# A change to a kernel

A Trainium2 kernel in raw Bass. Each change is traced through the code before it is run; then its result is given, and at the end why.

## The inputs

From the reference program:

~~~python
D_MODEL = 1024
BATCH = 1
SEQ = 512
DEPTH = 1
DEC_BATCH = 1
DEC_SEQ = 1024
PAST_LEN = 128
N_MEM = 256
GRID_W = 64
HEAD_DIM = 64
D_MIX = D_MODEL
D_SGU = D_MIX // 2
SGU_HEADS = D_SGU // HEAD_DIM
D_NA = D_MIX - D_SGU
NA_HEADS = D_NA // HEAD_DIM
D_IN = 2 * D_SGU + 3 * D_NA
CHUNK = 128
NA_KH_MAX = 8
NA_KW = 16
NA_QCOLS = 16
NA_KCOLS = 2 * NA_KW
N_COL_BLOCKS = GRID_W // NA_QCOLS
XA_HEADS = 4
XA_HEAD_DIM = 128
D_XA = XA_HEADS * XA_HEAD_DIM
N_GROUPS = 4
EXPERTS_PER_GROUP = 8
N_EXPERTS = N_GROUPS * EXPERTS_PER_GROUP
TOP_K_IN_GROUP = 2
D_EXPERT = 128
EPS = 1e-6
kernel_name = 'hymba_gmlp_natten_hmoe_encoder'
_drawn_inputs = setup_inputs
def setup_inputs(seed: int = 0) -> dict:
    key = jax.random.key(seed)
    ks = jax.random.split(key, 32)
    nrm = lambda k, shape, s: jax.random.normal(k, shape, jnp.float32) * s
    gain = lambda k, shape: 1.0 + 0.02 * jax.random.normal(k, shape, jnp.float32)
    L = DEPTH
    return {
        'x_prompt': nrm(ks[0], (BATCH, SEQ, D_MODEL), 1.0),
        'x_sample': nrm(ks[1], (DEC_BATCH, DEC_SEQ, D_MODEL), 1.0),
        'mem_prompt': nrm(ks[2], (BATCH, N_MEM, D_MODEL), 1.0),
        'mem_sample': nrm(ks[3], (DEC_BATCH, N_MEM, D_MODEL), 1.0),
        'g_mix': gain(ks[4], (L, D_MODEL)),
        'w_in': nrm(ks[5], (L, D_MODEL, D_IN), D_MODEL ** -0.5),
        'g_sgu_v': gain(ks[6], (L, D_SGU)),
        'sgu_w': nrm(ks[7], (L, SGU_HEADS, CHUNK, CHUNK), CHUNK ** -0.5),
        'sgu_b': 1.0 + nrm(ks[8], (L, SGU_HEADS, CHUNK), 0.02),
        'na_rpb': nrm(ks[9], (L, NA_HEADS, 2 * NA_KH_MAX - 1, 2 * NA_KW - 1), 0.1),
        'g_out_a': gain(ks[10], (L, D_SGU)),
        'g_out_b': gain(ks[11], (L, D_NA)),
        'w_out': nrm(ks[12], (L, D_MIX, D_MODEL), D_MIX ** -0.5),
        'g_xattn': gain(ks[13], (L, D_MODEL)),
        'g_mem': gain(ks[14], (L, D_MODEL)),
        'w_xq': nrm(ks[15], (L, D_MODEL, D_XA), D_MODEL ** -0.5),
        'w_xkv': nrm(ks[16], (L, D_MODEL, 2 * D_XA), D_MODEL ** -0.5),
        'w_xo': nrm(ks[17], (L, D_XA, D_MODEL), D_XA ** -0.5),
        'g_moe': gain(ks[18], (L, D_MODEL)),
        'w_router_group': nrm(ks[19], (L, D_MODEL, N_GROUPS), D_MODEL ** -0.5),
        'w_router_expert': nrm(ks[20], (L, D_MODEL, N_EXPERTS), D_MODEL ** -0.5),
        'w_exp_gate': nrm(ks[21], (L, N_EXPERTS, D_MODEL, D_EXPERT), D_MODEL ** -0.5),
        'w_exp_up': nrm(ks[22], (L, N_EXPERTS, D_MODEL, D_EXPERT), D_MODEL ** -0.5),
        'w_exp_down': nrm(ks[23], (L, N_EXPERTS, D_EXPERT, D_MODEL), D_EXPERT ** -0.5),
        'g_final': gain(ks[24], (D_MODEL,)),
    }
def setup_inputs(seed=0):
    import zlib
    import numpy as np
    out = dict(_drawn_inputs(seed))
    spreads = {}
    factors = {'g_sgu_v': 3.302,
     'sgu_b': 3.382,
     'g_out_a': 2.897,
     'g_out_b': 2.825,
     'g_xattn': 8.0,
     'g_mem': 5.429,
     'g_final': 8.114,
     'g_moe': 8.0}
    for name, (base, spread) in spreads.items():
        noise = np.random.default_rng([zlib.crc32(name.encode()), seed]).standard_normal(out[name].shape)
        drawn = base * np.exp(spread * noise) if base else spread * noise
        out[name] = __import__('jax').numpy.asarray(drawn.astype(out[name].dtype))
    for name, factor in factors.items():
        out[name] = (out[name] * factor).astype(out[name].dtype)
    return out
~~~

## The kernel

This version passes the check below. Parts that the changes do not touch are left out, as marked.

~~~python
import concourse.bass as bass
from concourse import mybir
from contextlib import ExitStack
F32 = mybir.dt.float32
F32R = mybir.dt.float32r
I32 = mybir.dt.int32
ALU = mybir.AluOpType
ACT = mybir.ActivationFunctionType
AX = mybir.AxisListType.X
P = 128
D = 1024
KT = D // P
SEQ_P, SEQ_S = 512, 1024
T = SEQ_P + SEQ_S
NT = T // P
CH = 512
NCH = T // CH
N_MEM = 256
HALF = 512
NH = 8
HD = 64
NPAIR = NH // 2
GW = 64
KC = 32
QC = 16
QROWS = 4
GTOK = QROWS * GW
NKG = T // GTOK
KREL = 12
XH = 4
NG, EPG = 4, 8
NE = NG * EPG
FE = 128
EPS = 1e-6
MASKED = -1.0e30
NA_SCALE = HD ** -0.5
XA_SCALE = P ** -0.5
NA_GROUPS = [((0, 1), 4, False), ((0, 1), 0, False),
             ((2, 3), 4, False), ((2, 3, 4), 0, True), ((3, 4, 5), 0, True), ((4, 5), 0, False)]
COL_START = [0, 8, 24, 32]
NOVER = (2 * T + NE * (P - 1)) // P - NE
NOVER += 4 - NOVER % 4
NBLK = NE + NOVER
TG = 4
RING = 6
W_RING = 10
OVER_SLOTS = (2, 6, 8, 9, 0, 1)
AHEAD = 6
EARLY = 4
# ... lines 50 to 56 stand in the diff
    with ctx:
        def sem(name):
            return ctx.enter_context(nc.semaphore(name))
        def pair(name):
            return [sem(f"{name}_{j}") for j in range(2)]
        used = [0]
        def at(kb, *shape, dt=F32):
            used[0] += 1
            base = nc.sbuf_base + (-nc.sbuf_base) % 32
            return nc.alloc_sbuf_tensor_at(f"at_{kb}_{used[0]}".replace(".", "_"), [P, *shape], dt, offset=base + int(kb * 1024))[:]
        bank = [ctx.enter_context(nc.psum_tensor(f"bank{i}", [P, 512], F32)) for i in range(8)]
        def dram(name, shape, dt=F32):
            return nc.dram_tensor(name, shape, dt, kind="Internal").ap()
        y_mix = dram("y_mix", [T, 2 * HALF])
        v_att = dram("v_att", [T, HALF])
        rpb_pad = dram("rpb_pad", [NH * 15, 96])
        xn_moe = dram("xn_moe", [T, D])
        y_tok = dram("y_tok", [N_EARLY + 2 * T, D])
        h_kept = dram("h_kept", [T, D])
        xT_hi_all, xT_lo_all = dram("xT_hi_all", [P, KT, T]), dram("xT_lo_all", [P, KT, T])
        ident = at(192, P)
        small = at(192.5, 224)
        g_mix, g_xattn, g_mem, g_out = (small[:, 8 * n:8 * n + 8] for n in range(4))
        sgu_b = small[:, 40:48]
        neg_half = small[:, 48:49]
        eps = small[:, 49:50]
        ms = small[:, 64:96]
        ms_eps = small[:, 96:128]
        rs = small[:, 128:160]
        na_st = small[:, 160:192]
        xa_st = small[:, 192:224]
        w_uvv = [at(16 * n, KT, HALF) for n in range(3)]
        x_in = [at(144 + 4 * j, D) for j in range(2)]
        w_uvv_lo = [at(16 * n, KT, HALF, dt=F32R) for n in range(3)]
        w_uvv_hi = [at(96 + 16 * n, KT, HALF, dt=F32R) for n in range(3)]
        x_hi = [at(152 + 4 * j, KT, P, dt=F32R) for j in range(2)]
        x_T = [at(160 + 4 * j, KT, P) for j in range(2)]
        x_lo = [at(160 + 4 * j, KT, P, dt=F32R) for j in range(2)]
        v_g, v_n, u_g, mixed, y_a = (at(168 + 2 * n, HALF) for n in range(5))
        y_an = [at(178 + 2 * j, HALF) for j in range(2)]
        v_st = [at(182 + 2 * j, HALF) for j in range(2)]
        sq_junk = at(186, HALF)
        x_junk0, x_junk = at(168, D), at(188, D)
        sgu_nat = at(188, NH, P)
        sgu_wT = at(194, NH, P)
        gv_row = at(198, HALF)
        na_bias = [at(kb, 2, 2, KREL, KC) for kb in (108, 96, 120, 108)]
        na_bias_row = [at(kb + 6, 2, 2, KREL, KC) for kb in (108, 96, 120, 108)]
        w_qk = [at(132 + 4 * j, KT, P) for j in range(2)]
        w_qk_hi = [at(kb, KT, P, dt=F32R) for kb in (140, 194)]
        w_qk_lo = [at(132 + 4 * j, KT, P, dt=F32R) for j in range(2)]
        xT_hi = [at(kb, KT, CH, dt=F32R) for kb in (48, 80, 16)]
        xT_lo = [at(kb, KT, CH, dt=F32R) for kb in (64, 32, 0)]
        bias_src = at(200, 3, 15, KC)
# ... lines 111 to 119 left out
        w_out_hi = [at(kb, KT, HALF, dt=F32R) for kb in (80, 168)]
# ... lines 121 to 124 left out
        y_hi = [at(kb, KT, P, dt=F32R) for kb in (202, 104)]
        y_lo = [at(116 + 4 * j, KT, P, dt=F32R) for j in range(2)]
        yb_junk = at(200, HALF)
        mem_in = [at(kb, D) for kb in (108, 112, 184, 188)]
        mem_junk = at(152, D)
        mem_T = [at(kb, KT, N_MEM) for kb in (160, 108)]
        mem_lo = [at(kb, KT, N_MEM, dt=F32R) for kb in (160, 108)]
        mem_hi = [at(kb, KT, N_MEM, dt=F32R) for kb in (152, 194)]
        w_xk, w_xv = at(128, KT, HALF), at(48, KT, HALF)
        w_xk_lo, w_xv_lo = at(128, KT, HALF, dt=F32R), at(48, KT, HALF, dt=F32R)
        w_xk_hi = [at(kb, KT, P, dt=F32R) for kb in (124, 144, 148, 72)]
# ... lines 136 to 138 left out
        hs = [at(kb, D) for kb in (104, 76, 124, 72)]
        w_xq, w_xq_lo = at(128, KT, HALF), at(128, KT, HALF, dt=F32R)
        w_xq_hi = [at(kb, KT, P, dt=F32R) for kb in (124, 144, 148, 72)]
# ... lines 142 to 144 left out
        h_T = [[at(kb, KT // 2, CH) for kb in kbs] for kbs in H_T_KB]
        h_lo = [[at(kb, KT // 2, CH, dt=F32R) for kb in kbs] for kbs in H_T_KB]
        h_hi = [at(kb, KT, CH, dt=F32R) for kb in (168, 48)]
        q_x = [at(kb, XH, CH) for kb in (152, 160, 194)]
        p_x = [at(108 + 2 * n, 2, N_MEM) for n in range(4)]
        pT_x = at(48, XH, 2, CH)
        o_hi, o_lo = at(128, XH, CH, dt=F32R), at(136, XH, CH, dt=F32R)
        gm_row = at(188, D)
        r_T = [at(144 + 4 * j, KT, P) for j in range(2)]
        w_rt = at(202, KT, NG + NE)
        logit = at(203.25, NT, NG + NE)
        gate = at(205, 2, NT)
        rank_of, first_of = at(205.25, 2, NT), at(205.375, 2, NT)
        slot_src = at(205.5, NBLK, dt=I32)
        slot_dst = at(206.5, NBLK, dt=I32)
        second = at(206.75, NBLK)
        over_e = at(205.75, NOVER, dt=I32)
        over_n = at(206.25, 1, dt=I32)
        chosen_e = at(152, NT, NE)
        so_far = at(153.5, NT + 1, NE)
        one = [at(kb, 2, TG, NE) for kb in (155.25, 164.25)]
        sel = at(156.25, TG, NE)
        one_rank = at(156.75, 2, TG, NE)
        in_place = [at(158 + 2 * k, TG, P, dt=F32R) for k in range(2)]
        in_block = at(162, 2, TG, NE, dt=F32R)
        rs8 = [at(163 + 0.125 * n, TG, EPG) for n in range(8)]
        rs1 = [at(164 + 0.03125 * n, TG) for n in range(8)]
        gates = [at(187.75 + 0.0625 * n, NT) for n in range(4)]
        r11 = at(168, NE, NT - 1)
        r23 = at(170, NOVER, NE)
        over_one, over_at_one = at(168, NT, NE), at(169.5, NT, NE)
        over_e_sums = [at(173 + 0.125 * n, NE) for n in range(4)]
        over_f = at(173.5, NOVER)
        rank_i, place_i = (at(kb, 2, NT, dt=I32) for kb in (174, 174.125))
        over_small = [at(174.25 + 0.125 * n, 2, NT) for n in range(5)]
        over_place = [at(188 + 2 * n, TG, P, dt=F32R) for n in range(2)]
        over_block = [at(175 + 0.5 * n, TG, NOVER, dt=F32R) for n in range(2)]
        iota_e = at(193.375, NE)
        iota_b = at(193.5, NOVER)
        iota_j = at(193.625, NT - 1)
        first_g = at(193.6875, NG)
        first_e = at(193.75, EPG)
        token = at(193.8125, 2, 2 * NT)[:, :, 0:NT]
        before = at(184.25, P)
        ones = at(184.75, P)
        iota_p = at(187, P)
        iota_blk = at(187.5, NBLK)
        slots_kb = [48, 60, 108, 0, 12, 24, 84, 36, 72, 96]
        w_gu = [at(kb, 2, KT, FE) for kb in slots_kb]
        w_gu_lo = [at(kb, 2, KT, FE, dt=F32R) for kb in slots_kb]
        w_dn = [at(kb + 8, D) for kb in slots_kb]
        w_gu_hi = [at(kb, 2, KT, FE, dt=F32R) for kb in (194, 160)]
        x_g = [at(120 + 4 * j, D) for j in range(RING)]
        x_gT = [at(144 + 4 * j, KT, P) for j in range(2)]
        x_gT_hi = [at(144 + 4 * j, KT, P, dt=F32R) for j in range(2)]
        x_gT_lo = [at(152 + 4 * j, KT, P, dt=F32R) for j in range(2)]
        y_st = [at(176 + 4 * j, D) for j in range(2)]
        silu_g = [at(184 + 0.5 * j, FE) for j in range(2)]
        e_out = [at(185 + 0.5 * j, FE) for j in range(2)]
        act_T = [at(186 + 0.5 * j, P) for j in range(2)]
# ... lines 205 to 211 stand in the diff
        w_in_here = [pair(f"w_in_here_{n}") for n in range(3)]
        g_mix_here = sem("g_mix_here")
        xT_stored, xT_here = pair("xT_stored"), [sem(f"xT_here_{n}") for n in range(NCH)]
        consts_here = sem("consts_here")
        sgu_w_gv_here = sem("sgu_w_gv_here")
        x_here = pair("x_here")
        w_qk_here = w_in_here[1]
        bias_here = sem("bias_here")
        vals_here = [sem(f"vals_here_{part}") for part in range(3)]
        v_stored, ya_stored = pair("v_stored"), pair("ya_stored")
        na_stored = pair("na_stored")
        pool_made, fill_made = (sem(n) for n in ("pool_made", "fill_made"))
        MADE_CONST, MADE_BIAS, MADE_LAST_BIAS, MADE_ROUTE = 4, 8, 9, 22
        x_sq, x_rs, xs_ready, xt_done = (pair(n) for n in ("x_sq", "x_rs", "xs_ready", "xt_done"))
        x_eps = sem("x_eps")
        xf_evac = sem("xf_evac")
        g_sgu_t, sgu_evac = sem("g_sgu_t"), sem("sgu_evac")
        v_done, u_done, v_gelu, u_gelu, v_sq, v_rs, vn_ready, mix_done, mix_bias, ya_mul, ya_sq, vya_eps, ya_rs, yan_ready = (
            sem(n) for n in ("v_done", "u_done", "v_gelu", "u_gelu", "v_sq", "v_rs", "vn_ready", "mix_done",
                             "mix_bias", "ya_mul", "ya_sq", "vya_eps", "ya_rs", "yan_ready"))
        att_done, att_copied = sem("att_done"), sem("att_copied")
        chunk2_done, qk_done, qk_evac_v, qk_evac_s = sem("chunk2_done"), pair("qk_done"), pair("qk_evac_v"), pair("qk_evac_s")
        hi_made, lo_made = sem("hi_made"), sem("lo_made")
        s_done, s_biased, p_exp, s_rcp = (sem(n) for n in ("s_done", "s_biased", "p_exp", "s_rcp"))
        pt_done, pt_evac_s, pt_evac_v, o_done, o_evac = (
            sem(n) for n in ("pt_done", "pt_evac_s", "pt_evac_v", "o_done", "o_evac"))
        w_out_here, w_kv_xo_here, w_xq_rt_here = (sem(n) for n in ("w_out_here", "w_kv_xo_here", "w_xq_rt_here"))
        rows_here, xr_here = pair("rows_here"), pair("xr_here")
        yb_ready, yt_done = pair("yb_ready"), pair("yt_done")
        yT_evac, wo_done, h_added = sem("yT_evac"), sem("wo_done"), pair("h_added")
        mem_here = sem("mem_here")
        n_sq, n_eps, n_rs, n_ready, nt_done, nt_evac = (sem(n) for n in ("n_sq", "n_eps", "n_rs", "n_ready", "nt_done", "nt_evac"))
        xn_stored = [sem(f"xn_stored_{n}") for n in range(4)]
        h_moved = sem("h_moved")
        mm_done, mm_evac = sem("mm_done"), sem("mm_evac")
        sx_done, sx_max, sx_neg, px_exp, sx_rcp, px_ready, ptx_done, ptx_evac = (
            sem(n) for n in ("sx_done", "sx_max", "sx_neg", "px_exp", "sx_rcp", "px_ready", "ptx_done", "ptx_evac"))
        route, route_exp, exp_done, chosen, count_done, slot_ready = (
            sem(n) for n in ("route", "route_exp", "exp_done", "chosen", "count_done", "slot_ready"))
        slots_done, table_ready = (
            sem(n) for n in ("slots_done", "table_ready"))
        w_e_here = [sem(f"w_e_here_{n}") for n in range(W_RING)]
        xg_here = [sem(f"xg_here_{n}") for n in range(RING)]
        xgt_done, xg_hi, xg_lo, gu_done, e_silu, e_act, act_turned, act_evac, y_done, y_evac_s, y_evac_v = (
            sem(n) for n in ("xgt_done", "xg_hi", "xg_lo", "gu_done", "e_silu", "e_act", "act_turned", "act_evac",
                             "y_done", "y_evac_s", "y_evac_v"))
        y_sent = pair("y_sent")
        f_add, f_out = sem("f_add"), sem("f_out")
        yg_here, out_sent = [*rows_here, *(sem(f"yg_here_{n}") for n in range(2, AHEAD))], sem("out_sent")
        patch_here = [*x_here, *xT_stored]
        sum_done = wo_done
        y_filled = mem_here
        def patch_count(t):
            return (16 * (NT // 2 - 1) if t % 4 < 2 else 32 * NT // 2) + 32
        def added_count(t):
            return 2 * len(BY_PE) + 2 * (BY_DVE.index(t) + 1)
        def n_final(t):
            return FINAL_ORDER.index(t)
        def with_halves(t):
            return n_final(t) + 1 + len([u for u in BY_PE if n_final(u) <= n_final(t)])
        def y_landed(eng, t):
            eng.wait_ge(yg_here[t % AHEAD], yg_count(t))
            if 0 < t < EARLY:
                eng.wait_ge(patch_here[t % 4], patch_count(t))
# ... lines 276 to 499 left out
        def _(sp):
# ... lines 501 to 665 left out
            for k in range(2):
                for row in (N_EARLY + k * T, k * EARLY * P):
                    sp.dma_start(y_tok[row:row + EARLY * P], a["x_prompt"][0][0:EARLY * P]).then_inc(y_filled, 16)
            for t in range(2 * TPC):
                keep_rows(t)
            sp.wait_ge(mm_done, n_groups["o", NCH - 1, XH - 1] + 1)
            for e in range(3):
                load_expert(e)
            sp.wait_ge(h_moved, 16 * 2 * TPC)
            sp.wait_ge(n_ready, n_norms["moe", 2] + 1)
            load_expert(3)
            sp.wait_ge(n_ready, n_norms["moe", 5] + 1)
            load_expert(4)
            keep_rows(8)
            sp.wait_ge(h_moved, 16 * 9)
            sp.wait_ge(n_ready, n_norms["moe", 8] + 1)
            load_expert(5)
            for t in (9, 10, 11):
                keep_rows(t)
            sp.wait_ge(mm_done, n_groups["xo", NT - 1, 1] + 1)
            load_expert(6)
            sp.wait_ge(h_moved, 16 * NT)
            sp.wait_ge(n_ready, n_norms["moe", 11] + 1)
            load_expert(7)
            sp.wait_ge(mm_done, len(groups))
            for j in range(4):
                sp.wait_ge(xn_stored[j], 16 * NT // 4)
            load_expert(8)
            load_expert(9)
            for e in range(W_RING, NE):
                sp.wait_ge(gu_done, e - W_RING + 1)
                load_gate_up(e, e % W_RING)
                sp.wait_ge(y_done, e - W_RING + 1)
                load_down(e, e % W_RING)
            sp.wait_ge(table_ready, 4)
            def load_overflow(b, j, n, i, half):
                slot, _ = over_weights(n, i)
                e = sp.value_load(over_e[0:1, bass.ds(b - NE, 1)], min_val=0, max_val=NE - 1)
                sp.wait_ge(y_done, b - RING + 1)
                load_gate_up(e, slot)
                load_down(e, slot)
            overflow_blocks(sp, load_overflow)
            sp.wait_ge(y_done, 28)
            for t in range(NT):
                sp.dma_start(H[:, t], h_kept[t * P:(t + 1) * P]).then_inc(h_moved, 16)
            sp.dma_start(gf_row, a["g_final"].partition_broadcast(P)).then_inc(consts_here, 16)
            def load_y(t):
                if t >= AHEAD:
                    sp.wait_ge(yg_here[t % AHEAD], yg_count(t - AHEAD))
                for k in range(2):
                    row = N_EARLY + k * T + t * P
                    sp.dma_start(y_g[t][k], y_tok[row:row + P]).then_inc(yg_here[t % AHEAD], 16)
            for j in range(2):
                sp.wait_ge(y_sent[j], 16 * NE // 2)
            for t in range(EARLY):
                load_y(t)
            used = sp.value_load(over_n[0:1, 0:1], min_val=0, max_val=NOVER)
# ... lines 723 to 728 stand in the diff
                g, base = t // 2, 0 if t < SEQ_P // P else SEQ_P // GTOK
                y = y_prompt if t < SEQ_P // P else y_sample
                y = y[0, (g - base) * GTOK:(g - base + 1) * GTOK].rearrange("(r n c) d -> n c r d", n=4, c=QC)
                for n in range(2):
                    sp.dma_start(y[2 * (t % 2) + n], y_g[t][0][n * HD:(n + 1) * HD]).then_inc(out_sent, 16)
            sp.wait_ge(out_sent, 32 * NT)
            for j in range(4):
                sp.wait_ge(xn_stored[j], 16 * NT // 4)
        @blk.gpsimd
        def _(pool):
            xp, xsm = a["x_prompt"][0], a["x_sample"][0]
            pool.memset(neg_half, -0.5).then_inc(pool_made, 1)
            pool.memset(eps, EPS).then_inc(pool_made, 1)
            pool.memset(ident, 0.0).then_inc(pool_made, 1)
            pool.wait_ge(pool_made, 3)
            pool.affine_select(out=ident, in_=ident, compare_op=ALU.not_equal, fill=1.0, base=0,
                               pattern=[[-1, P]], channel_multiplier=1).then_inc(pool_made, 1)
            def rsqrt(col, squares, n_sq, eps_sem, n_eps, out_sem):
                pool.wait_ge(squares, n_sq)
                pool.tensor_tensor(ms_eps[:, col:col + 1], ms[:, col:col + 1], eps, ALU.add).then_inc(eps_sem, 1)
                pool.wait_ge(eps_sem, n_eps)
                pool.tensor_tensor(rs[:, col:col + 1], ms_eps[:, col:col + 1], neg_half, ALU.pow).then_inc(out_sem, 1)
            def load_x(rows, i, j):
                pool.wait_ge(xt_done[j], i)
                pool.dma_start(x_in[j], rows).then_inc(x_here[j], 16)
            def norm_x(i, j):
                rsqrt(j, x_sq[j], i + 1, x_eps, 2 * i + j + 1, x_rs[j])
            def store_xT(i, j):
                t = 2 * i + j
                pool.wait_ge(lo_made, (LO_X0 if is_first(i, j) else split_x(t)) + 1)
                for whole, part in ((xT_hi_all, x_hi), (xT_lo_all, x_lo)):
                    pool.dma_start(whole[:, :, bass.ds(t * P, P)], part[j].bitcast(F32)).then_inc(xT_stored[j], 16)
            def tile_work(i, j, last, next_rows):
                t = 2 * i + j
                if j == 0:
                    norm_x(i, 1)
                    if is_first(i, j):
                        store_xT(0, 0)
                elif not last:
                    norm_x(i + 1, 0)
                if next_rows is not None:
                    load_x(next_rows(j), i + 1, j)
                rsqrt(2, v_sq, t + 1, vya_eps, 2 * t + 1, v_rs)
                if not last:
                    store_xT(*((i, 1) if j == 0 else (i + 1, 0)))
                rsqrt(3, ya_sq, t + 1, vya_eps, 2 * t + 2, ya_rs)
            norm_x(0, 0)
            for j in range(2):
                tile_work(0, j, False, lambda j: xp[(2 + j) * P:(3 + j) * P])
            with pool.Fori(1, NT // 2 - 1) as i:
                for j in range(2):
                    tile_work(i, j, False, lambda j: xsm[bass.ds((2 * (i + 1) + j) * P - SEQ_P, P)])
            pool.wait_ge(bias_here, 32 + 16 * 3 * QC)
            pool.tensor_scalar(bias_src, bias_src, 1.0 / NA_SCALE, 0.0, ALU.mult, ALU.add).then_inc(pool_made, 1)
# ... lines 783 to 803 left out
                pool.memset(so_far[:, 0], 0.0).then_inc(pool_made, 1)
                pool.wait_ge(pool_made, MADE_ROUTE - 1)
                pool.affine_select(out=before, in_=before, compare_op=ALU.is_gt, fill=0.0, base=0,
                                   pattern=[[1, P]], channel_multiplier=-1).then_inc(pool_made, 1)
            for n in range(len(norms)):
                rsqrt(norm_col(n), n_sq, n + 1, n_eps, n + 1, n_rs)
                if n == n_norms["moe", 0]:
                    routing_constants()
            pool.wait_ge(mm_done, len(groups))
            pool.wait_ge(xn_stored[2], 16 * NT // 4)
            for j in range(RING):
                pool.memset(x_g[j], 0.0).then_inc(pool_made, 1)
            pool.wait_ge(pool_made, MADE_ROUTE + RING)
            pool.wait_ge(table_ready, 1)
            for j in range(4):
                pool.wait_ge(xn_stored[j], 16 * NT // 4)
            def gather(b):
                pool.indirect_dma_start(out=x_g[b % RING], out_offset=None, in_=xn_moe,
                                        in_offset=bass.IndirectOffsetOnAxis(ap=slot_src[:, b:b + 1], axis=0),
                                        bounds_check=T - 1, oob_is_err=False).then_inc(xg_here[b % RING], 16)
            def scatter(b):
                pool.wait_ge(y_evac_s, b + 1)
                pool.wait_ge(y_evac_v, b + 1)
                pool.indirect_dma_start(out=y_tok, out_offset=bass.IndirectOffsetOnAxis(ap=slot_dst[:, b:b + 1], axis=0), in_=y_st[b % 2],
                                        in_offset=None, bounds_check=N_EARLY + 2 * T - 1, oob_is_err=False).then_inc(y_sent[b % 2], 16)
            for b in range(RING):
                gather(b)
            pool.wait_ge(y_filled, 16 * 8)
            pool.wait_ge(table_ready, 2)
            for b in range(NE):
                pool.wait_ge(xgt_done, 2 * (b + 1))
                if b + RING == NE:
                    pool.wait_ge(table_ready, 4)
                gather(b + RING)
                scatter(b)
            used = pool.value_load(over_n[0:1, 0:1], min_val=0, max_val=NOVER)
            with ExitStack() as nested:
                for b in range(NE, NBLK):
                    nested.enter_context(pool.If(used > b - NE))
                    if b + RING < NBLK:
                        pool.wait_ge(xgt_done, 2 * (b + 1))
                        gather(b + RING)
                    scatter(b)
            def patch(t):
                pool.wait_ge(yg_here[t % AHEAD], yg_count(t))
                for k in range(2):
                    pool.indirect_dma_start(out=y_g[t][k], out_offset=None, in_=y_tok,
                                            in_offset=bass.IndirectOffsetOnAxis(ap=patch_row[:, k, t:t + 1], axis=0),
                                            bounds_check=N_EARLY - 1, oob_is_err=False).then_inc(patch_here[t % 4], 16)
            def final_rsqrt(t):
                col, n = n_final(t), with_halves(t)
                mean = ms[:, col:col + 1]
                if t in BY_PE:
                    pool.wait_ge(n_sq, len(norms) + n)
# ... lines 858 to 864 stand in the diff
                if 2 + n < EARLY:
                    patch(2 + n)
        @blk.scalar
        def _(act):
            def square_x(i, j):
                first = isinstance(i, int) and i == 0
                if first:
                    act.wait_ge(rows_here[j], 16)
                else:
                    act.wait_ge(x_here[j], 16 * i)
                if not first:
                    act.wait_ge(g_sgu_t, 3)
                if not is_first(i, j):
                    act.wait_ge(x_sq[1 - j], i + j)
                nc.scalar.activation(x_junk0 if first else x_junk, x_in[j], ACT.Square,
                                     scale=D ** -0.5, accum_out=ms[:, j:j + 1]).then_inc(x_sq[j], 1)
            def split_w_in(n, half):
                ks = slice(KT // 2 * half, KT // 2 * (half + 1))
                act.wait_ge(w_in_here[n][half], 16)
                make_hi(act, HI_W_IN[n, half], w_uvv_hi[n][:, ks], w_uvv[n][:, ks])
            def split_x_tile(i, j):
                t = 2 * i + j
                act.wait_ge(xf_evac, 2 * (t + 1))
                if not is_first(i, j):
                    act.wait_ge(att_done, t - 1)
                    act.wait_ge(xT_stored[j], 32 * i)
                make_hi(act, HI_X0 if is_first(i, j) else split_x(t), x_hi[j], x_T[j])
            def split_w(i, j):
                act.wait_ge(w_qk_here[j], 16 * (i + 2))
                act.wait_ge(qk_done[j], i)
                make_hi(act, split_w_qk(i, j), w_qk_hi[j], w_qk[j])
            act.dma_start(g_rows[0:KT], a["g_mix"][0].rearrange("(k p) -> k p", p=P)).then_inc(g_mix_here, 16)
            square_x(0, 0)
            split_w_in(1, 0)
            split_x_tile(0, 0)
            split_w_in(1, 1)
            for half in range(2):
                split_w_in(0, half)
            square_x(0, 1)
            for half in range(2):
                split_w_in(2, half)
            def copy_att(i, j):
                t = 2 * i + j
                act.wait_ge(att_done, t + 1)
                act.wait_ge(v_stored[j], 16 * i)
                nc.scalar.activation(v_st[j], bank[4][:], ACT.Copy).then_inc(att_copied, 1)
                act.wait_ge(att_copied, t + 1)
                act.dma_start(v_att[bass.ds(t * P, P)], v_st[j]).then_inc(v_stored[j], 16)
            def tile_work(i, j, last):
                t = 2 * i + j
                nxt = (i, 1) if j == 0 else (i + 1, 0)
                if last:
                    copy_att(i, j)
                elif is_first(i, j):
# ... lines 919 to 1135 left out
            for t in FINAL_ORDER:
                col = n_final(t)
                if t in BY_DVE:
                    act.wait_ge(f_add, added_count(t))
# ... lines 1140 to 1142 left out
                m = BY_PE.index(t)
# ... lines 1144 to 1148 left out
        def _(dve):
# ... lines 1150 to 1509 left out
            def patch_rows():
                for k, first in ((0, 2 * T), (1, T + EARLY * P)):
                    row = over_small[0][:, k, 0:EARLY]
                    step(nc.vector.scalar_tensor_tensor(row, is_over[:, k, 0:EARLY], float(-FAR), token[:, k, 0:EARLY], ALU.mult, ALU.add))
# ... lines 1514 to 1524 left out
            def overflow_table():
# ... lines 1526 to 1532 left out
                step(nc.vector.tensor_scalar(second_at, code, float(-T), float(T - EARLY * P), ALU.is_ge, ALU.mult))
                step(nc.vector.tensor_scalar(early, source, float(EARLY * P), None, ALU.is_lt))
                step(nc.vector.scalar_tensor_tensor(back, second_at, float(N_EARLY), early, ALU.add, ALU.mult))
                nc.vector.scalar_tensor_tensor(slot_dst[:, cols], code, float(2 * T + N_EARLY), back, ALU.add, ALU.subtract).then_inc(table_ready, 1)
            def make_diag(m):
                for k in range(2):
                    nc.vector.tensor_scalar(diag[m][k], ident, gate[:, k, BY_PE[m]:BY_PE[m] + 1], None, ALU.mult).then_inc(f_add, 1)
# ... lines 1540 to 1564 left out
                dve.wait_ge(xgt_done, 2 * b + 2)
                dve.wait_ge(gu_done, b - 1)
                nc.vector.tensor_copy(x_gT[j][:, 4:8], bank[1][:].rearrange("p (k t) -> p k t", k=4)).then_inc(xg_lo, 2)
            def gated(b, j):
                dve.wait_ge(e_silu, b + 1)
                dve.wait_ge(act_turned, b - 1 if not isinstance(b, int) or b >= 1 else 0)
                nc.vector.tensor_tensor(e_out[j], silu_g[j], bank[2 + j][:, FE:2 * FE], ALU.mult).then_inc(e_act, 1)
            def evac_y(b, j, half):
                dve.wait_ge(y_done, b + 1)
                dve.wait_ge(y_sent[j], 16 * half)
                nc.vector.tensor_copy(y_st[j][:, HALF:], bank[6][:]).then_inc(y_evac_v, 1)
            for h in range(2):
                split_expert(0, h)
            keep_experts(2)
            gate_values()
            count_overflow()
            split_xg(0)
            for b in range(NE):
                if b + 1 < NE:
                    split_xg(b + 1)
                    split_expert(b + 1, 0)
                else:
                    copy_xg(NE, NE % 2)
                gated(b, b % 2)
                if b + 1 < NE:
                    split_expert(b + 1, 1)
                overflow_work(b)
                if b >= 1:
                    evac_y(b - 1, (b - 1) % 2, (b - 1) // 2)
            evac_y(NE - 1, (NE - 1) % 2, (NE - 1) // 2)
            def overflow(b, j, n, i, half):
                gated(b, j)
                copy_xg(b + 1, 1 - j)
                evac_y(b, j, half)
            dve.wait_ge(table_ready, 4)
            overflow_blocks(dve, overflow)
            dve.wait_ge(consts_here, 16 * 7)
            dve.wait_ge(h_moved, 16 * 2 * NT)
            def add_experts(t):
                y_landed(dve, t)
                for k in range(2):
                    if k == 1:
                        dve.wait_ge(f_add, added_count(t) - 1)
                    nc.vector.scalar_tensor_tensor(H[:, t], y_g[t][k], gate[:, k, t:t + 1], H[:, t], ALU.mult, ALU.add).then_inc(f_add, 1)
            def scale_rows(t):
                col = n_final(t)
                dve.wait_ge(n_rs, len(norms) + col + 1)
                r = rs[:, col:col + 1]
                if t in BY_DVE:
                    nc.vector.scalar_tensor_tensor(y_g[t][0], H[:, t], r, gf_row, ALU.mult, ALU.mult).then_inc(f_out, 1)
                    return
                for half, b in enumerate(SUM_BANKS[BY_PE.index(t) % 3]):
                    cols = slice(half * HALF, (half + 1) * HALF)
                    nc.vector.scalar_tensor_tensor(y_g[t][0][:, cols], bank[b][:], r, gf_row[:, cols], ALU.mult, ALU.mult).then_inc(f_out, 1)
# ... lines 1619 to 1629 stand in the diff
                scale_rows(t)
        @blk.tensor
        def _(pe):
            pe.wait_ge(pool_made, MADE_CONST)
            def transpose_x(i, j):
                pe.wait_ge(xs_ready[j], i + 1)
                pe.wait_ge(xf_evac, 2 * (2 * i + j))
                for k in range(KT):
                    last = nc.tensor.transpose(bank[k // 4][:, (k % 4) * P:(k % 4 + 1) * P], x_in[j][:, k * P:(k + 1) * P], ident)
                last.then_inc(xt_done[j], 1)
            def project(i, j, out, n, done):
                split_products(out[:], [(x_hi[j][:, k], x_lo[j][:, k], w_uvv_hi[n][:, k], w_uvv_lo[n][:, k])
                                        for k in range(KT)]).then_inc(done, 1)
            def project_first_v():
                halves = [range(KT // 2 * half, KT // 2 * (half + 1)) for half in range(2)]
                for half, ks in enumerate(halves):
                    pe.wait_ge(hi_made, max(HI_W_IN[1, half], HI_X0) + 1)
                    for k in ks:
                        nc.tensor.matmul(bank[2][:], x_hi[0][:, k], w_uvv_hi[1][:, k], start=(k == 0), stop=False)
                    pe.wait_ge(lo_made, LO_X0 + 1)
                    for k in ks:
                        nc.tensor.matmul(bank[2][:], x_lo[0][:, k], w_uvv_hi[1][:, k], start=False, stop=False)
                for half, ks in enumerate(halves):
                    pe.wait_ge(lo_made, LO_W_IN[1, half] + 1)
                    for k in ks:
                        last = nc.tensor.matmul(bank[2][:], x_hi[0][:, k], w_uvv_lo[1][:, k], start=False, stop=(k == KT - 1))
                last.then_inc(v_done, 1)
            def project_first(out, n, done):
                for k in range(KT):
                    if n == 2 and k == KT // 2:
                        turn_gating_weights()
                    if k % (KT // 2) == 0:
                        pe.wait_ge(lo_made, LO_W_IN[n, k // (KT // 2)] + 1)
                    nc.tensor.matmul(out[:], x_hi[0][:, k], w_uvv_hi[n][:, k], start=(k == 0), stop=False)
                    nc.tensor.matmul(out[:], x_hi[0][:, k], w_uvv_lo[n][:, k], start=False, stop=False)
                    last = nc.tensor.matmul(out[:], x_lo[0][:, k], w_uvv_hi[n][:, k], start=False, stop=(k == KT - 1))
                last.then_inc(done, 1)
            def turn_gating_weights():
                pe.wait_ge(sgu_w_gv_here, 32)
                for n in range(2):
                    for h in range(4 * n, 4 * n + 4):
                        turned = nc.tensor.transpose(bank[6 + n][:, (h % 4) * P:(h % 4 + 1) * P], sgu_nat[:, h], ident)
                    turned.then_inc(g_sgu_t, 1)
            pe.wait_ge(g_mix_here, 16)
            nc.tensor.transpose(bank[7][:, 0:KT], g_rows[0:KT], ident[0:KT, 0:KT]).then_inc(g_sgu_t, 1)
            transpose_x(0, 0)
            def tile_work(i, j, last):
                t = 2 * i + j
                first = is_first(i, j)
                if not first:
                    pe.wait_ge(lo_made, split_x(t) + 1)
                if last:
                    pe.wait_ge(att_copied, t)
                    project(i, j, bank[4], 2, att_done)
# ... lines 1684 to 1934 left out
                pe.wait_ge(xg_lo, 2 * b)
                for k in range(KT):
                    mm = nc.tensor.transpose(bank[k // 4][:, (k % 4) * P:(k % 4 + 1) * P], x_g[n].rearrange("p (q k) -> p k q", k=KT)[:, k], ident)
                    if k % 4 == 3:
                        mm.then_inc(xgt_done, 1)
            def gate_up(b):
                j = b % 2
                pe.wait_ge(lo_made, split_expert_at(b, 1) + 1 - XH * NCH)
                pe.wait_ge(xg_lo, 2 * (b + 1))
                if b >= 2:
                    pe.wait_ge(e_act, b - 1)
                split_products(bank[2 + j][:, 0:2 * FE].rearrange("p (h f) -> p h f", h=2),
                               [(x_gT_hi[j][:, k], x_gT_lo[j][:, k], w_gu_hi[j][:, :, k], w_gu_lo[b % W_RING][:, :, k])
                                for k in range(KT)]).then_inc(gu_done, 1)
            def gate_up_whole(b, j, slot, n_loads):
                pe.wait_ge(w_e_here[slot], 48 * (n_loads + 1))
                pe.wait_ge(xg_hi, 2 * (b + 1))
                pe.wait_ge(xg_lo, 2 * (b + 1))
                pe.wait_ge(e_act, b - 1)
                for k in range(KT):
                    mm = nc.tensor.matmul(bank[2 + j][:, 0:2 * FE].rearrange("p (h f) -> p h f", h=2), x_gT[j][:, k], w_gu[slot][:, :, k],
                                          start=(k == 0), stop=(k == KT - 1))
                mm.then_inc(gu_done, 1)
            def transpose_act(b, j):
                pe.wait_ge(e_act, b + 1)
                pe.wait_ge(act_evac, b)
                nc.tensor.transpose(bank[4][:, 0:P], e_out[j], ident).then_inc(act_turned, 1)
            def down(b, j, slot):
                pe.wait_ge(act_evac, b + 1)
                pe.wait_ge(y_evac_s, b)
                pe.wait_ge(y_evac_v, b)
                for k in range(2):
                    mm = nc.tensor.matmul(bank[5 + k][:], act_T[j], w_dn[slot][:, k * HALF:(k + 1) * HALF], start=True, stop=True)
                mm.then_inc(y_done, 1)
            transpose_xg(0, 0, 0)
            for b in range(NE):
                transpose_xg(b + 1, (b + 1) % RING, (b + 1) // RING)
                gate_up(b)
                if b >= 1:
                    down(b - 1, (b - 1) % 2, (b - 1) % W_RING)
                if 8 <= b < 14:
                    overflow_slots(b - 8)
                transpose_act(b, b % 2)
            down(NE - 1, (NE - 1) % 2, (NE - 1) % W_RING)
            def overflow(b, j, n, i, half):
                slot, n_loads = over_weights(n, i)
                gate_up_whole(b, j, slot, n_loads)
                transpose_xg(b + 1, *over_rows(n + 1, i))
                transpose_act(b, j)
                down(b, j, slot)
            pe.wait_ge(table_ready, 4)
            overflow_blocks(pe, overflow)
            pe.wait_ge(h_moved, 16 * 2 * NT)
            for m, t in enumerate(BY_PE):
# ... lines 1989 to 1999 stand in the diff
                    for half in range(2):
                        last = nc.tensor.matmul(bank[banks[half]][:], diag[m][k], y_g[t][k][:, half * HALF:(half + 1) * HALF],
                                                start=False, stop=(k == 1))
                last.then_inc(sum_done, 1)
        return nc
INPUTS = ["x_prompt", "x_sample", "mem_prompt", "mem_sample", "g_mix", "w_in", "g_sgu_v", "sgu_w", "sgu_b", "na_rpb",
          "g_out_a", "g_out_b", "w_out", "g_xattn", "g_mem", "w_xq", "w_xkv", "w_xo", "g_moe", "w_router_group",
          "w_router_expert", "w_exp_gate", "w_exp_up", "w_exp_down", "g_final"]
def kernel(**inputs):
    import numpy as np
    import concourse.bacc as bacc
    from concourse.bass_utils import run_bass_kernel_spmd
    nc = bacc.Bacc("TRN2", target_bir_lowering=False, num_devices=1)
    arrays, aps = {}, {}
    for name in INPUTS:
        v = np.ascontiguousarray(inputs[name])
        arrays[f"in_{name}"] = v
        aps[name] = nc.dram_tensor(f"in_{name}", v.shape, mybir.dt.from_np(v.dtype), kind="ExternalInput").ap()
    outs = [nc.dram_tensor(f"out_{n}", (1, rows, D), F32, kind="ExternalOutput").ap() for n, rows in (("prompt", SEQ_P), ("sample", SEQ_S))]
    hymba_encoder(nc, aps, *outs)
    r = run_bass_kernel_spmd(nc, [arrays], core_ids=[0])
    return tuple(r.results[0][n] for n in ("out_prompt", "out_sample"))
~~~

## The check

Each version is built for the chip and then run in the instruction-level simulator with its race detector on. The run must end, and the outputs must be finite and agree with the reference within bounds. A version can fail by a data race, a semaphore race, a deadlock, NaN or inf, wrong values, a read of memory that it has not written, or a refusal by the build. The simulator fills memory that was never written with NaN and refuses most reads of bytes that still belong to an earlier tile. The race detector takes semaphore waits and drains, with what follows from them, as order. Queue order serves between TensorE's matmuls and transposes, except in the row-tile case below; on another engine it does not order a compute instruction's write after an earlier compute instruction's read, whatever the distance. It also counts as data races, when nothing orders them, two engines on one PSUM bank and 32-partition quadrant, reads included; two matmuls from different row tiles of one tiling mode into one bank and quadrant; and two Pool instructions in which different Q7 cores both read or both write the same 16 partitions, the cores being counted from each operand's start partition. A wait on an engine's compute instruction covers its earlier compute instructions. Most reads of SBUF or PSUM bytes last written under another tensor's name are refused, padding included.

## Change 1, to the kernel above

~~~diff
--- before.py
+++ after.py
@@ -50,7 +50,7 @@
 N_EARLY = 2 * EARLY * P
 FAR = 2 * T
 FINAL_ORDER = (0, 4, 5, 1, 6, 2, 8, 3, 10, 7, 11, 9)
-BY_PE = (1, 2, 3, 7, 9)
+BY_PE = (0, 1, 2, 3, 7, 9)
 BY_DVE = tuple(t for t in FINAL_ORDER if t not in BY_PE)
 def hymba_encoder(nc, a, y_prompt, y_sample):
     ctx = ExitStack()
@@ -205,7 +205,7 @@
         patch_row = at(205.875, 2, EARLY, dt=I32)
         over_to = [at(170 + 0.125 * n, NOVER) for n in range(4)]
         y_g = [[at(kb + 4 * n, D) for n in range(2)] for kb in (152, 160, 168, 194, 48, 56, 64, 72, 80, 88, 96, 104)]
-        diag = [[at(kb + 0.5 * k, P) for k in range(2)] for kb in (202, 203, 204, 112, 113)]
+        diag = [[at(kb + 0.5 * k, P) for k in range(2)] for kb in (202, 203, 204, 112, 113, 114)]
         SUM_BANKS = ((4, 7), (0, 1), (2, 3))
         gf_row = at(188, D)
         blk = ctx.enter_context(nc.Block())
@@ -723,6 +723,8 @@
             sp.wait_ge(y_sent[0], 16 * (NE // 2) + 16 * ((used + 1) // 2))
             sp.wait_ge(y_sent[1], 16 * (NE // 2) + 16 * (used // 2))
             for t in range(EARLY, NT):
+                if t == EARLY + 2:
+                    sp.wait_ge(patch_here[1], patch_count(1))
                 load_y(t)
             for t in FINAL_ORDER:
                 sp.wait_ge(f_out, with_halves(t))
@@ -858,7 +860,7 @@
                     pool.tensor_tensor(mean, mean, ms[:, NT + col:NT + col + 1], ALU.add).then_inc(n_eps, 1)
                     pool.wait_ge(n_eps, len(norms) + n - 1)
                 rsqrt(col, n_sq, len(norms) + n, n_eps, len(norms) + n, n_rs)
-            pool.wait_ge(f_add, 2 * len(BY_PE))
+            pool.wait_ge(f_add, 2 * 3 + 1)
             patch(1)
             for n, t in enumerate(FINAL_ORDER):
                 final_rsqrt(t)
@@ -1619,11 +1621,11 @@
             used = dve.value_load(over_n[0:1, 0:1], min_val=0, max_val=NOVER)
             dve.wait_ge(y_sent[0], 16 * (NE // 2) + 16 * ((used + 1) // 2))
             dve.wait_ge(y_sent[1], 16 * (NE // 2) + 16 * (used // 2))
-            for m in (3, 4):
+            for m in range(3, len(BY_PE)):
                 make_diag(m)
-            add_experts(0)
+            for t in BY_DVE[0:2]:
+                add_experts(t)
             scale_rows(0)
-            add_experts(BY_DVE[1])
             for t in FINAL_ORDER[1:]:
                 if t in BY_DVE[1:-1]:
                     add_experts(BY_DVE[BY_DVE.index(t) + 1])
@@ -1989,11 +1991,11 @@
                 if m >= 3:
                     pe.wait_ge(f_out, with_halves(BY_PE[m - 3]))
                 banks = SUM_BANKS[m % 3]
-                if m > 0:
+                if m > 1:
                     y_landed(pe, t)
                 for half in range(2):
                     nc.tensor.matmul(bank[banks[half]][:], ident, H[:, t, half * HALF:(half + 1) * HALF], start=True, stop=False)
-                if m == 0:
+                if m <= 1:
                     y_landed(pe, t)
                 pe.wait_ge(f_add, 2 * (m + 1))
                 for k in range(2):
~~~

### Trace

1. The diff, hunk by hunk.
 - `BY_PE` gains tile 0; `BY_DVE`, `added_count` and `with_halves` follow.
 - `diag` gains a sixth pair at 114 and 114.5 KiB.
 - SP: before `load_y(6)` a wait on `patch_here[1]`.
 - Pool: the wait before `patch(1)` becomes `f_add >= 7` (it was 10).
 - DVE: `make_diag` for m = 3, 4, 5; tiles 4 and 5 are added before `scale_rows(0)`.
 - PE: for m = 1, as for m = 0, `y_landed` now stands after the two identity matmuls that open the banks.

2. Tile lists. `FINAL_ORDER` is 0,4,5,1,6,2,8,3,10,7,11,9, so `BY_DVE` = (4,5,6,8,10,11) and `BY_PE` is still in final order. `with_halves(0)` = 0+1+1 = 2, and `scale_rows(0)` now takes the PE branch with two `f_out` increments. `with_halves(4)` = 3, `with_halves(5)` = 4, `with_halves(1)` = 4+2 = 6. These match the increments in DVE order.

3. `f_add`. Six diags give 12 increments. `added_count(4)` = 12+2 = 14 and `added_count(5)` = 16. Inside `add_experts(4)` the k = 1 wait is for 13, which the k = 0 instruction supplies. In the loop, t = 5 adds 6, t = 6 adds 8, t = 8 adds 10, t = 10 adds 11, so every tile is added before it is scaled. All increments come from DVE, in order, so no wait can be met by a different engine's increment.

4. Space of the new diag. 114 to 115 KiB lies above `y_g[11]` (104 to 112) and the pairs at 112 and 113. It lies inside slot 2's `w_gu` (108 to 116), an overflow weight slot. Are PE's reads of that weight over? `make_diag(5)` comes after DVE's waits on the final `y_sent` counts. Those follow the scatter of the last overflow block, which follows its down product, and that follows its gate product on PE. The write is ordered. PE reads `diag[5]` after `f_add >= 12`.

5. Pool's `f_add >= 7`. Diags 0 to 2 are not in the printed DVE code after `overflow_blocks`, and the tail makes only m from 3 on, so counts 1 to 6 come earlier. Count 7 is the first instruction of `make_diag(3)`, which follows both `y_sent` waits. So `patch(1)` still reads `y_tok` only after every scatter has landed, and its own wait on `yg_here[1]` orders it after `load_y(1)`. The lower count closes.

6. SP's new wait. Can it form a cycle? `patch_count(1)` = 16*5+32 = 112 on `x_here[1]`, that is 80 from the earlier loads plus two patch DMAs of 16. `patch(1)` needs count 7 of `f_add` and `load_y(1)`. DVE reaches count 7 after `consts_here`, `h_moved` and `y_sent`, and SP has issued its share of those before this point. None needs `load_y(6)`. There is no cycle.

7. Tile 0 without a patch. `y_landed` skips the patch for t = 0. A tile has 128 tokens with distinct experts per token, so an expert receives at most 128 from the first tile and none overflows. The values remain sound.

8. PE, m = 0. Banks 4 and 7 are opened after `h_moved`. Bank 4's last reader is the copy counted by `act_evac`, and `down(b)` waits `act_evac >= b + 1`. Bank 7 does not appear in the printed expert code. Then come `yg_here[0]` and `f_add >= 2`, and the diag products. This closes.

9. PE, m = 1. `SUM_BANKS[1]` is (0, 1). The opening matmul writes `bank[0]` and `bank[1]` with `start=True`, and its predecessors on PE are only m = 0's waits. Who last used these banks? `transpose_xg` writes them, and DVE reads bank 1: `nc.vector.tensor_copy(x_gT[j][:, 4:8], bank[1][:]...).then_inc(xg_lo, 2)`. Is that read ordered before the new write?

10. Case with no overflow block. The last `transpose_xg` is block 32, at b = 31. On DVE `copy_xg(32)` precedes `gated(31)`, and PE's `transpose_act(31)` waits `e_act >= 32`. That covers DVE's read of bank 1.

11. Case with overflow, last used block b = 32. PE runs `gate_up_whole(32)`, `transpose_xg(33)`, `transpose_act(32)`, `down(32)`. DVE runs `gated(32)`, then `copy_xg(33)`, then `evac_y(32)`. PE's waits after the transpose are `e_act >= 33`, met by `gated(32)` before the copy; `act_evac >= 32`, `act_evac >= 33` and `y_evac_s >= 32`, which no printed DVE function increments; and `y_evac_v >= 32`, met by `evac_y(31)`, also before the copy. None covers `copy_xg(33)`. The same holds for a later last block such as 35: `copy_xg(36)` stands after `gated(35)` and after `evac_y(34)`.

12. Do m = 0's waits cover it? `f_add >= 2` is reached before the overflow section (step 5). `h_moved` comes from SP loads gated by `y_done >= 28` and by `load_overflow`'s `y_done >= b - RING + 1`, which are PE counts. `yg_here[0]` needs `load_y(0)`, which SP issues after `y_sent[j] >= 16 * NE // 2` = 256. That speaks for the 32 regular blocks, not for overflow ones. So no printed wait orders DVE's last `copy_xg` before PE's start on bank 1.

13. What ordered it before? With `if m > 0` the second PE tile met `y_landed` first, whose `patch_here` wait follows Pool's `f_add` wait, itself after DVE's overflow work. The moved line now puts that chain behind the bank's first write. For m = 2 (banks 2, 3) `y_landed` for tile 2 still stands in front, and m >= 3 also waits on `f_out`.

14. Does overflow occur? The mean is 3072/32 = 96 assignments per expert and the limit is 128. `g_xattn` near 8 and `g_mem` near 5.4 make the cross-attention peaked, so many tokens share memory rows and routing is likely uneven. At least one expert above 128 is probable but not proved from the printed lines. `overflow_blocks` itself is left out; the verdict assumes it adds no closing wait.

15. Weighing. Counts, the new diag, the patch wait and SP's wait all close. The Trainium skill's PSUM page says to guard PSUM with semaphores by bank and quadrant, whatever the address; here PE opens bank 1 with no order after DVE's read of the speculative next block. The operands fill whole banks, so quadrants do not separate them. With an overflow block the forecast is a data race on PSUM; without one, the version would pass.

Verdict before the run: it fails with a data race (chance of passing: 17 in 100).

### Result

The version failed with a data race.

~~~text
PsumBankConflict: PSUM bank conflict (core 0): PE WRITE(bank1) and the earlier DVE READ(bank1) both use PSUM bank 1, partitions 0-31, and nothing orders them: the earlier instruction is DVE instruction #1208 and engine PE is only synchronized with DVE instructions through #1207.
Prior Instruction I-6650 : DVE TensorCopy out=[dt.float32@at_148_250_298_set+512:[[1024, 128], [1, 512]]] in=[dt.float32@bank1_set:[[512, 128], [1, 512]]]  update:S[xg_lo]+=2
Current Instruction I-13031 :  PE Matmult out=[dt.float32@bank1_set:[[512, 128], [1, 512]]] in=[dt.float32@at_0_66_114_set+1536:[[12288, 128], [1, 512]], dt.float32@at_192_1_49_set:[[128, 128], [1, 128]]] start_tensor_calc=True stop_tensor_calc=False tile_size=(128, 128) tile_position=(0, 0) 
~~~

## Trying a fix

Steps 9 to 13 found this. PE's write to bank1, from H offset 1536, is m = 1's second opening matmul. DVE instruction #1208, into at_148, is the speculative `copy_xg` of an odd block after overflow; PE was synchronized only through #1207.

~~~diff
--- before.py
+++ after.py
@@ -1992,4 +1992,6 @@
                     pe.wait_ge(f_out, with_halves(BY_PE[m - 3]))
                 banks = SUM_BANKS[m % 3]
+                if m == 1:
+                    pe.wait_ge(f_add, 2 * 3 + 1)
                 if m > 1:
                     y_landed(pe, t)
~~~

Count 7 of `f_add` is the first increment of `make_diag(3)`, which DVE issues after its last `copy_xg`, so PE's opening of bank 1 is now ordered. Tile 1's opening still precedes its patch. DVE reaches count 7 without PE's final sums, so no cycle arises. All `f_add` increments are DVE's. The remaining risk is a second fault later in the tail, in left-out ScalarE lines for tile 0. Chance of passing: 87 in 100.

The patched version passed the check.

The run confirms that `f_add >= 7` before m = 1's opening closes the reported gap; it was not run on a chip. The patch cures the fault and keeps the opening ahead of PE's wait for tile 1's patch. The try's sentence that the opening precedes the patch itself says too much: Pool's `patch(1)` waits for the same count 7, and nothing orders the two. It gives up opening banks 0 and 1 before DVE has passed its `y_sent` waits and made the first diag of `make_diag(3)`. The read of bank 1 is printed and reported; that it belongs to `copy_xg`, whose first lines are left out, and that diags 0 to 2 come earlier, rests on left-out lines.

## Why change 1 failed

The deciding rule, in the check and in the Trainium skill's PSUM page, is that two engines must not use one bank and quadrant together. In the passing kernel, PE met tile 1's patch wait before it opened banks 0 and 1, and that patch followed `f_add >= 10`, raised by DVE after the overflow work.

A chip is exposed too: an overlap raises `PSUM_COLLISION`. Not run.

The trace in hindsight. The forecast before the run of the change was right. Steps 7 and 11 to 13 decided it: tile 0 has no patch wait, `e_act >= 33` is met before `copy_xg(33)`, and tile 1's patch wait follows the write.

Step 5 placed diags 0 to 2 before the overflow section, and step 8 used the copy behind `act_evac`; both rest on left-out lines. Step 14 guessed that an overflow block occurs and assumed that `overflow_blocks` closes nothing. The odd `x_gT` buffer, with `copy_xg(NE, NE % 2)` being even, makes the first likely, and the reported missing order settles the second for this pair. The patched version passed, so no second fault stood behind the first.

To carry over. When a change puts an item without the usual wait first in a loop, or moves a wait behind the instruction that opens a PSUM bank, check the bank's last use by another engine, read or write, speculative copies included, and find a remaining wait that reaches past that use.
